# A change to a kernel

A Trainium2 kernel in Tile. Each change is traced through the code before it is run; then its result is given, and at the end why.

## The inputs

From the reference program:

~~~python
D_MODEL = 1024
BATCH = 1
SEQ = 1024
DEPTH = 2
CTX_LEN = 256
GRID_W = 64
N_MIXERS = 2
N_ATTN_LAYERS = (DEPTH + 1) // 2
N_SSD_LAYERS = DEPTH // 2
EPS = 1e-6
ATTN_HEAD_DIM = 64
ATTN_HEADS = D_MODEL // ATTN_HEAD_DIM
ATTN_KV_HEADS = 4
ATTN_GROUP = ATTN_HEADS // ATTN_KV_HEADS
ATTN_WIDTH = ATTN_HEADS * ATTN_HEAD_DIM
ATTN_KV_WIDTH = ATTN_KV_HEADS * ATTN_HEAD_DIM
ATTN_IN = 2 * ATTN_WIDTH + 2 * ATTN_KV_WIDTH
WINDOW = 128
BLOCK = 128
ROPE_BASE = 10000.0
SSD_WIDTH = 2 * D_MODEL
SSD_HEAD_DIM = 64
SSD_HEADS = SSD_WIDTH // SSD_HEAD_DIM
SSD_GROUPS = 8
SSD_HEADS_PER_GROUP = SSD_HEADS // SSD_GROUPS
SSD_STATE = 128
SSD_CONV = 5
SSD_CHUNK = 128
SSD_CONV_DIM = SSD_WIDTH + 2 * SSD_GROUPS * SSD_STATE
SSD_IN = SSD_WIDTH + SSD_CONV_DIM + 2 * SSD_HEADS
kernel_name = "hybrid_swa_ssd_diffusion_prefix"
_drawn_inputs = setup_inputs
def setup_inputs(seed: int = 0) -> dict:
    key = jax.random.key(seed)
    ks = jax.random.split(key, 20)
    f32 = jnp.float32
    nrm = lambda k, shape, s: jax.random.normal(k, shape, f32) * s
    dt0 = jnp.exp(jax.random.uniform(ks[12], (N_SSD_LAYERS, 2, SSD_HEADS), f32,
                                     math.log(1e-3), math.log(1e-1)))
    return {
        'x': nrm(ks[0], (BATCH, SEQ, D_MODEL), 1.0),
        'c': nrm(ks[1], (BATCH, D_MODEL), 1.0),
        'ctx': nrm(ks[2], (BATCH, CTX_LEN, D_MODEL), 1.0),
        'c_ctx': nrm(ks[3], (D_MODEL,), 1.0),
        'w_ada': nrm(ks[4], (DEPTH, D_MODEL, 3 * D_MODEL), 0.5 * D_MODEL ** -0.5),
        'b_ada': nrm(ks[5], (DEPTH, 3 * D_MODEL), 0.02),
        'attn_w_in': nrm(ks[6], (N_ATTN_LAYERS, D_MODEL, ATTN_IN), D_MODEL ** -0.5),
        'attn_sink': nrm(ks[7], (N_ATTN_LAYERS, ATTN_HEADS), 0.5),
        'attn_w_out': nrm(ks[8], (N_ATTN_LAYERS, ATTN_WIDTH, D_MODEL), ATTN_WIDTH ** -0.5),
        'ssd_w_in': nrm(ks[9], (N_SSD_LAYERS, D_MODEL, SSD_IN), D_MODEL ** -0.5),
        'ssd_conv_w': nrm(ks[10], (N_SSD_LAYERS, SSD_CONV, SSD_CONV_DIM), SSD_CONV ** -0.5),
        'ssd_conv_b': nrm(ks[11], (N_SSD_LAYERS, SSD_CONV_DIM), 0.02),
        'ssd_dt_bias': dt0 + jnp.log(-jnp.expm1(-dt0)),
        'ssd_a_log': jnp.log(jax.random.uniform(ks[13], (N_SSD_LAYERS, 2, SSD_HEADS), f32, 1.0, 16.0)),
        'ssd_d': 1.0 + nrm(ks[14], (N_SSD_LAYERS, SSD_HEADS), 0.1),
        'ssd_norm_w': 1.0 + nrm(ks[15], (N_SSD_LAYERS, SSD_WIDTH), 0.1),
        'ssd_w_out': nrm(ks[16], (N_SSD_LAYERS, SSD_WIDTH, D_MODEL), SSD_WIDTH ** -0.5),
        'final_norm_w': 1.0 + nrm(ks[17], (D_MODEL,), 0.1),
    }
def setup_inputs(seed=0):
    import zlib
    import numpy as np
    out = dict(_drawn_inputs(seed))
    spreads = {}
    factors = {'ctx': 3.868, 'attn_sink': 8.0, 'ssd_conv_b': 6.717, 'ssd_d': 4.949}
    for name, (base, spread) in spreads.items():
        noise = np.random.default_rng([zlib.crc32(name.encode()), seed]).standard_normal(out[name].shape)
        drawn = base * np.exp(spread * noise) if base else spread * noise
        out[name] = __import__('jax').numpy.asarray(drawn.astype(out[name].dtype))
    for name, factor in factors.items():
        out[name] = (out[name] * factor).astype(out[name].dtype)
    return out
~~~

## The kernel

This version passes the check below. Parts that the changes do not touch are left out, as marked.

~~~python
from collections import deque
from contextlib import ExitStack
import concourse.bass as bass
import concourse.tile as tile
from concourse import mybir
from concourse._compat import with_exitstack
from concourse.masks import make_identity
F32 = mybir.dt.float32
BF16 = mybir.dt.bfloat16
F32R = mybir.dt.float32r
AF = mybir.ActivationFunctionType
ALU = mybir.AluOpType
PSUM = bass.MemoryType.PSUM
DRAM = bass.MemoryType.DRAM
P = 128
D = 1024
KT = D // P
LAT = 1024
CTX = 256
# ... lines 20 to 27 left out
G = 8
R = 4
HP = 64
NST = 128
NCH = LAT // P
NCC = CTX // P
SW = 2048
BUFS = dict(
    wr=2, wh=2, wl=2, arow=1, rr512=2, sqt=3, ut=3, ar=3, ah=2, al=2,
# ... lines 37 to 43 stand in the diff
AHEAD = 1
PACE = 4
PARTS = 8
SLACK = (0, 0, 0)
QC = 5
TAILP = (3, 7)
N512, N256 = 0.229, 0.120
# ... lines 51 to 58 stand in the diff
        self.q, self.late, self.now, self.lag = deque(), deque(), 0.0, 0.0
    def extend(self, steps):
        self.q.extend(steps)
    append = lambda self, step: self.q.append(step)
    def pop(self):
        if not self.q:
            self.late.popleft()[1]()
            return
        f = self.q.popleft()
        if isinstance(f, tuple):
            self.late.extend((self.now + f[0], x) for x in f[1])
        else:
            f()
    def run(self, cost):
        self.now += cost
        self.lag += cost
        while self.lag >= POST and self.q:
            self.pop()
            self.lag -= POST
        while self.late and self.late[0][0] <= self.now:
            self.late.popleft()[1]()
    def drain(self, n):
        while n and (self.q or self.late):
            self.pop()
# ... lines 83 to 85 left out
class Kernel:
    def __init__(self, ctx, tc, a, dump=None):
        self.ctx, self.tc, self.nc, self.a = ctx, tc, tc.nc, a
        self.dump = dump or {}
        self.n = 0
    def pool(self, name, bufs=1, space=None, ctx=None, side=None):
        kw = {} if side is None else {"side": side}
        if space is not None:
            kw["space"] = space
        if space != DRAM:
            kw["reuse_waits"] = "tile"
        return (ctx or self.ctx).enter_context(self.tc.tile_pool(name=name, bufs=bufs, **kw))
    def t(self, pool, shape, dt, tag, bufs=None):
        self.n += 1
        kw = {"bufs": bufs or BUFS.get(tag, 1)}
        return pool.tile(shape, dt, tag=tag, name=f"{tag}_{self.n}", **kw)
# ... lines 102 to 130 left out
    def load_cond(self, p):
# ... lines 132 to 135 left out
        nc.scalar.activation(th, cc, AF.Tanh, scale=0.5)
        nc.vector.tensor_scalar_mul(cc, cc, 0.5)
        cs = self.csf = t(cp, [P, KT, 2], F32, "cs")
        nc.vector.scalar_tensor_tensor(cs, in0=th, scalar=1.0, in1=cc, op0=ALU.add, op1=ALU.mult)
# ... lines 140 to 146 left out
        st = {}
# ... lines 148 to 155 left out
                    nc.tensor.matmul(st["ps"][32 * j : 32 * j + 32], self.cs[:, k, :], st[j], start=k == 0, stop=k == KT - 1)
# ... lines 157 to 169 left out
    def split_w(self, raw, shape, eng=None, pool=None):
# ... lines 171 to 175 left out
        (eng or nc.vector).tensor_tensor(l, raw, h, op=ALU.subtract)
        return h, l
    def load_w(self, src, kt=KT, cols=P, eng=None, pool=None):
        raw = self.t(self.wp, [P, kt, cols], F32, "wr")
        self.nc.sync.dma_start(raw, src.rearrange("p (k c) -> p k c", k=kt))
        return self.split_w(raw, [P, kt, cols], eng, pool)
    def mm3(self, ps, pairs, first=True, last=True):
# ... lines 183 to 189 left out
    def load_halves(self, src, eng=None):
        return [self.load_w(src[:, e * 512 : (e + 1) * 512], 4, eng=eng) for e in range(2)]
    def proj_h(self, pspool, ws, rH, rL, i, tag="pj", m=P):
        out = []
        for _ in self.proj_g(out, pspool, ws, rH, rL, i, tag, m):
# ... lines 195 to 199 left out
        ps = self.t(pspool, [P, 1024 if tag == "S" else 512], F32, tag)
# ... lines 201 to 208 left out
        ps = self.t(pspool, [P, 512], F32, "pj")
# ... lines 210 to 246 left out
    def layer0(self):
        nc, t, a = self.nc, self.t, self.a
        cps = ExitStack()
        BUFS.update(S=1, pj=6, aps=2, wr=7, qf=2, ql=2, wh=4, wl=4)
# ... lines 251 to 255 left out
        self.cs = t(wvp, [P, KT, 32], F32, "cs32")
# ... lines 257 to 260 left out
        c0 = ExitStack()
# ... lines 262 to 285 left out
        nc, t, ps = self.nc, self.t, self.psA
# ... lines 287 to 290 left out
    def rstd_n(self, pool, pn, n, width, size=512, rout=None, dout=None):
        nc, t, ps = self.nc, self.t, self.psA
# ... lines 293 to 296 left out
        dg = t(*(dout or (pool, [P, 512], F32, "sqt"))).rearrange("p (b n) -> p b n", b=4)[:, :nb]
        nc.vector.tensor_tensor(dg, self.ident.unsqueeze(1).broadcast_to([P, nb, P]), rc.unsqueeze(2).broadcast_to([P, nb, P]), op=ALU.mult)
# ... lines 299 to 303 left out
    def norm0(self, c0, p):
        nc, t, a = self.nc, self.t, self.a
        ps, u, m = self.psA, self.up, self.mod[0]
# ... lines 307 to 315 left out
        def weight(src):
            raw = t(self.wp, [P, 4, P], F32, "wr")
# ... lines 318 to 336 left out
        st = {}
# ... lines 338 to 350 left out
        def spread(i, rc, n):
            nb = n // P
            nc.gpsimd.tensor_tensor(rc[:, :nb], rc[:, :nb], self.mhalf[:, :nb], op=ALU.pow)
            dg = t(p1, [P, 512], F32, "sqt", 2).rearrange("p (b n) -> p b n", b=4)[:, :nb]
# ... lines 355 to 455 left out
        nc.vector.stream_shuffle(b, ps, mask=[(j + 16) % 32 for j in range(32)])
# ... lines 457 to 497 left out
    def qkvg(self, p, wk, wvp):
        nc, t, a = self.nc, self.t, self.a
        ps = self.psA
# ... lines 501 to 535 left out
        def fill(m):
            for f in ada[:m]:
                f()
            del ada[:m]
# ... lines 540 to 551 left out
    def att_front(self, p, x, i, j, b):
        nc, t = self.nc, self.t
        ps = self.psA
# ... lines 555 to 573 left out
        for r in range(R):
            S = t(ps, [P, 1024], F32, "S")
# ... lines 576 to 580 left out
            sm = t(p, [P, 640], F32, "sm")
            nc.vector.tensor_tensor_reduce(out=sm[:, :W], in0=Sv, in1=self.mask[:, m0 : m0 + W], scale=-SCALE, scalar=self.nsink[:, 4 * j + r : 4 * j + r + 1],
                                           op0=ALU.add, op1=ALU.min, accum_out=nm[:, r : r + 1])
            nc.scalar.activation(sm[:, :W], sm[:, :W], AF.Exp, bias=nm[:, r : r + 1], scale=-1.0, accum_out=sums[:, r : r + 1])
            sms.append(sm)
        es = t(p, [P, R], F32, "es")
        nc.gpsimd.tensor_tensor(es, nm, self.sink[:, 4 * j : 4 * j + 4], op=ALU.add)
        nc.scalar.activation(es, es, AF.Exp)
        nc.gpsimd.tensor_tensor(sums, sums, es, op=ALU.add)
        rs = t(p, [P, 2, 2, HD], F32, "rs", 2)
        nc.vector.reciprocal(sums, sums)
        nc.gpsimd.tensor_copy(rs, sums.rearrange("p (x e) -> p e x", e=2).unsqueeze(3).broadcast_to([P, 2, 2, HD]))
        return j, b, i, o, kb, sms, sg, rs
    def att_back(self, p, st, oH, oL, tick):
        nc, t = self.nc, self.t
        ps = self.psA
        j, b, i, o, kb, sms, sg, rs = st
        pv = t(ps, [P, 512], F32, "pv")
        for x, bb in enumerate(kb):
            pt = t(ps, [P, R, P], F32, "pt")
            for r in range(R):
                nc.tensor.transpose(pt[:, r, :], sms[r][:, x * P : (x + 1) * P], self.ident)
            ph = t(p, [P, R * P], F32R, "ph")
            pl = t(p, [P, R * P], F32R, "pl")
            ptf = pt.rearrange("p r n -> p (r n)")
            nc.scalar.copy(ph, ptf)
            nc.vector.tensor_sub(pl, ptf, ph)
            nc.tensor.matmul(pv, self.v[:, bb, j, :], ph, start=x == 0, stop=False)
            mm = nc.tensor.matmul(pv, self.v[:, bb, j, :], pl, start=False, stop=x == len(kb) - 1)
            self.last.append(mm.ins)
            tick()
        pt = t(ps, [P, 512], F32, "pt")
        for e in range(2):
            nc.tensor.transpose(pt[:, e * P : (e + 1) * P], rs[:, e].rearrange("p x d -> p (x d)"), self.ident)
        nc.vector.tensor_mul(sg, sg, pt[:, : 2 * P].rearrange("p (a n) -> p a n", a=2))
        co = t(p, [HD, 512], F32, "co")
        nc.scalar.copy(co, pv[HD:, :])
        ot = t(p, [P, 2, P], F32, "ot")
        for e in range(2):
            nc.vector.tensor_add(ot[e * HD : (e + 1) * HD].rearrange("p a n -> p (a n)"), pv[:HD, e * 256 : (e + 1) * 256], co[:, e * 256 : (e + 1) * 256])
        nc.gpsimd.tensor_tensor(ot, ot, sg, op=ALU.mult)
        oh = oH[i][:, 2 * j : 2 * j + 2, o : o + P]
        nc.scalar.copy(oh, ot)
        nc.gpsimd.tensor_tensor(oL[i][:, 2 * j : 2 * j + 2, o : o + P], ot, oh, op=ALU.subtract)
# ... lines 625 to 631 stand in the diff
        pq = self.pool("qp1", ctx=cq)
        BUFS.update(qf=2, rope_b=1, qh=1, ql=1)
        self.load_rope(pq, 512, 512)
        oH, oL = [None] * 3, [None] * 3
        self.qz = [t(p, [P, R, P], F32R, f"qz{z}") for z in range(2)]
        for z in range(2):
            nc.vector.memset(self.qz[z][(1 - z) * HD : (2 - z) * HD].bitcast(F32), 0.0)
        def qg1(src, out, x):
            w = self.load_halves(a[src][x], nc.gpsimd)
            yield
            pj = []
            yield from self.proj_g(pj, ps, w, self.uH, self.uL, 1, parts=PARTS)
            out(pq, pj[0], x, 1)
        def out_steps(i):
# ... lines 646 to 655 stand in the diff
                nc.sync.dma_start(h1, self.xin(i)[m * P : (m + 1) * P, :])
                out = []
                yield from self.proj_g(out, ps, w, oH, oL, i, "S" if i == 1 and m % 3 else "pj", parts=1 if i == 1 else PARTS)
                pj = out[0]
                nc.vector.scalar_tensor_tensor(h1, in0=pj[:, :n], scalar=self.mod[0][:, 16 + m, c : c + 1], in1=h1, op0=ALU.mult, op1=ALU.add)
                nc.sync.dma_start(self.h_d[m][i], h1)
                if m == 0:
                    st["acc"] = t(p, [P, n], F32, "sqa")
                    nc.scalar.activation(st["acc"], h1, AF.Square)
                else:
                    sq = t(p, [P, n], F32, "ut")
                    nc.scalar.activation(sq, h1, AF.Square)
                    nc.gpsimd.tensor_tensor(st["acc"], st["acc"], sq, op=ALU.add)
            def fin():
                yield
                p = self.po
                r = self.rstd(p, ps, st["acc"], n, D)
                self.alloc_u(i)
                for k in range(KT):
                    if i == 1:
                        h = st[k]
                    else:
                        h = t(p, [P, n], F32, "h1")
                        nc.sync.dma_start(h, self.h_d[k][i])
                    self.modulate(1, h, r, i, k)
            return [lambda m=m: one(m) for m in range(KT)] + [fin]
        pr = [lambda x=x: qg1("wq", self.q_out, x) for x in range(8)] + [lambda x=x: qg1("wg", self.g_out, x) for x in range(8)]
        fill = {2: pr[:QC], 0: pr[QC:], 1: out_steps(2) + out_steps(0)}
        total = {2: QC * PARTS, 0: (16 - QC) * PARTS, 1: 16 * PARTS + 2}
# ... lines 685 to 688 left out
        self.last = []
        cur = nxt = None
        def tick(flush=False):
            nonlocal cur, nxt
            seen[i] += 1
            while done[i] < (total[i] if flush else min(total[i], -(-total[i] * seen[i] // count[i]))):
                with self.tc.high_priority(offset=-300), self.tc.issue_after(self.last[max(-len(self.last), -PACE)]):
                    if cur is None:
                        cur = nxt or fill[i].pop(0)()
# ... lines 698 to 705 stand in the diff
                done[i] += 1
        pend = [self.att_front(p, x, *units[x]) for x in range(AHEAD)]
        for x, (i, j, b) in enumerate(units):
            if oH[i] is None:
                if i == 1:
                    i = 0
                    tick(True)
                    i = 1
                    cq.close()
                    self.po = self.pool("op", ctx=c0)
# ... lines 716 to 718 left out
            if x + AHEAD < len(units):
                pend.append(self.att_front(p, x + AHEAD, *units[x + AHEAD]))
            self.att_back(p, pend.pop(0), oH, oL, tick)
        tick(True)
        ckv.close()
        self.cf = ExitStack()
        self.pf = self.pool("front", ctx=self.cf, side="right")
        self.cdt = ExitStack()
# ... lines 727 to 734 stand in the diff
            for i, (s, n) in enumerate(TT):
                self.dump_split("u1", self.uH[i], self.uL[i], i, n, s)
    def layer1(self, c0):
        with ExitStack() as c1:
            self.ssd(c1)
    def ssd_consts(self, p):
        nc, t, a = self.nc, self.t, self.a
        ps = self.psA
        NT = NCH + NCC
# ... lines 744 to 750 left out
        self.nw = t(p, [P, 16], F32, "nw")
        nc.sync.dma_start(self.nw, a["norm_w"])
        self.dsk = t(p, [P, 32], F32, "dsk")
        nc.sync.dma_start(self.dsk, a["ssd_d"].broadcast_to([P, 32]))
        self.half = t(p, [P, 1], F32, "half")
        nc.vector.memset(self.half, -0.5)
# ... lines 757 to 764 stand in the diff
        nc.vector.memset(self.before, 1)
        nc.gpsimd.affine_select(out=self.before, in_=self.before, pattern=[[-1, P]], compare_op=ALU.is_gt, fill=0, base=0, channel_multiplier=1)
        eal_d = t(dr, [1, 64, NT], F32, "eald")
        q = self.pdt
        wr = t(self.wp, [P, KT, P], F32, "wr")[:, :, :64]
        nc.sync.dma_start(wr, a["w_dt"].rearrange("p (k c) -> p k c", k=KT))
        wh = t(q, [P, KT, 64], F32R, "wdth")
        nc.scalar.copy(wh, wr)
# ... lines 773 to 778 left out
        nc.scalar.activation(al, al, AF.Exp)
# ... lines 780 to 787 left out
        for i in (2, 0, 1):
            n = TT[i][1]
            pj = self.proj(ps, (wh, wl), i, tag="psX", m=64)
            nc.scalar.activation(dts[:, where[i] : where[i] + n], pj[:64, :n], AF.Identity, bias=db)
        for lo, n, chunks in ((0, 768, (0, 1, 2, 3, 8, 9)), (768, 512, (4, 5, 6, 7))):
            nb = n // P
            dt = dts[:, lo : lo + n]
            if lo:
                q = self.pool("dtp2", ctx=self.cdt, side="right")
            w1, w2, w3 = [t(q, [64, n], F32, x) for x in ("w1", "w2", "w3")]
            nc.vector.scalar_tensor_tensor(w1, in0=dt, scalar=-1.0, in1=dt, op0=ALU.mult, op1=ALU.min)
            nc.scalar.activation(w1, w1, AF.Exp)
# ... lines 800 to 803 left out
            nc.scalar.activation(w3, w2, AF.Exp, scale=-1.0)
            nc.vector.tensor_mul(w1, w1, w3)
            nc.vector.tensor_add(w1, w1, w2)
            nc.vector.scalar_tensor_tensor(dt, in0=dt, scalar=0.0, in1=w1, op0=ALU.max, op1=ALU.add)
# ... lines 808 to 811 left out
            nc.vector.tensor_scalar(out=da, in0=dt, scalar1=al, scalar2=None, op0=ALU.mult)
            acs = w3
            nc.vector.tensor_tensor_scan(out=acs[:32], data0=keep[:32, :n], data1=da[:32], initial=0.0, op0=ALU.mult, op1=ALU.add)
            nc.vector.tensor_tensor_scan(out=acs[32:, ::-1], data0=keep[32:, :n][:, ::-1], data1=da[32:, ::-1], initial=0.0, op0=ALU.mult, op1=ALU.add)
# ... lines 816 to 821 left out
            nc.scalar.activation(et, tot, AF.Exp)
# ... lines 823 to 827 left out
            nc.vector.tensor_sub(dd.rearrange("p (c n) -> p c n", n=P), tot.unsqueeze(2).broadcast_to([64, nb, P]), av)
            nc.scalar.activation(dd, dd, AF.Exp)
            nc.vector.tensor_mul(dd, dd, dt)
            nc.scalar.activation(acs, acs, AF.Exp)
            for b, c in enumerate(chunks):
                sl = slice(b * P, (b + 1) * P)
                pt = t(ps, [P, 256], F32, "psX")
                nc.tensor.transpose(pt[:, 0:64], dd[:, sl], self.ident[:64, :64])
                nc.scalar.copy(self.dtdec[:, c, :], pt[:, 0:64])
                if c < NCH:
                    nc.tensor.transpose(pt[:, 64:128], acs[:, sl], self.ident[:64, :64])
                    nc.tensor.transpose(pt[:, 128:192], dt[:, sl], self.ident[:64, :64])
# ... lines 840 to 847 stand in the diff
        steps = [lambda: nc.scalar.activation(acc[:, lo:hi], raw[:, lo:hi], AF.Identity, scale=self.cw[:, x, 2:3], bias=self.cb[:, x : x + 1])]
        def tap(j):
            a, b = max(lo, 2 - j), min(hi, n + 2 - j)
            nc.vector.scalar_tensor_tensor(acc[:, a:b], in0=raw[:, a + j - 2 : b + j - 2], scalar=self.cw[:, x, j : j + 1], in1=acc[:, a:b], op0=ALU.mult, op1=ALU.add)
        return steps + [lambda j=j: tap(j) for j in (0, 1, 3, 4)]
    def silu(self, raw, acc):
# ... lines 854 to 859 stand in the diff
        uH, uL = self.uH, self.uL
        def weights(src, kt, cols):
            w = {}
            raw = t(self.wp, [P, kt, cols], F32, "wr")
            nc.sync.dma_start(raw, src.rearrange("p (k c) -> p k c", k=kt))
            def high():
                w["h"] = t(self.wp, [P, kt, cols], F32R, "wh")
                nc.scalar.copy(w["h"], raw)
            def low():
                w["l"] = t(self.wp, [P, kt, cols], F32R, "wl")
                nc.vector.tensor_sub(w["l"], raw, w["h"])
            w["steps"] = [high, low]
            return w
        def need(w):
            while "l" not in w:
                post.pop()
# ... lines 876 to 879 left out
        def natural(raw, acc, dst, o, n):
            steps = []
            def tr(lo, hi):
                for x in range(lo, hi):
                    nc.tensor.transpose(raw[:, x * P : (x + 1) * P], acc[:, x * P : (x + 1) * P], self.ident)
            def ev(d, lo, hi):
                nc.scalar.copy(d[:, :, o : o + P], raw[:, lo * P : hi * P].rearrange("p (c n) -> p c n", n=P))
            for d, lo, hi in dst:
                steps.append(lambda lo=lo, hi=hi: tr(lo, hi))
                steps.append(lambda d=d, lo=lo, hi=hi: ev(d, lo, hi))
            return [(LATE, steps)]
        tiles = [(16 + g, "bT"), (2 * g, 0), (2 * g + 1, 1), (24 + g, "cT")]
        st["xn"] = [t(p, [P, 4, R * HP], F32, "xn4") for _ in range(2)] + [t(p, [P, NCC, R * HP], F32, "xn2")]
        st["bn"] = [t(p, [P, 4, NST], F32, "bn4") for _ in range(2)] + [t(p, [P, NCC, NST], F32, "bn2")]
        st["sz"] = []
        loads = [wx(x) for x, _ in tiles] + [wz(0), wz(1)]
        w = first or loads[0]()
        if first is None:
            post.extend(w["steps"])
        for n, (x, kind) in enumerate(tiles):
            need(w)
            cur, w = w, loads[n + 1]()
            nat = {"bT": ("bn", 0), 0: ("xn", 0), 1: ("xn", P)}.get(kind)
            wh, wl = cur["h"], cur["l"]
            if nat:
                raw = t(ps, [P, 512], F32, "psD")[:, :CTX]
                for k in range(KT):
                    for y, (l, r) in enumerate(((wh, uH), (wh, uL), (wl, uH))):
                        nc.tensor.matmul(raw, l[:, k, :], r[2][:, k, :], start=k + y == 0, stop=k == KT - 1 and y == 2)
# ... lines 909 to 914 stand in the diff
                for y, (l, r) in enumerate(((wh, uH), (wh, uL), (wl, uH))):
                    for i in range(2):
                        nc.tensor.matmul(raw[:, 512 * i : 512 * i + 512], l[:, k, :], r[i][:, k, :], start=k + y == 0, stop=k == KT - 1 and y == 2)
                        yield N512
                if k == 3:
                    post.extend(w["steps"])
            post.extend(self.taps(x, raw, acc, 0, LAT, LAT) + self.silu(raw, acc))
            if nat:
                post.extend(natural(raw, acc, [(st[nat[0]][i], 4 * i, 4 * i + 4) for i in range(2)], nat[1], 8))
            def done(kind=kind, acc=acc):
                st[kind] = acc
            post.append((LATE, [done]) if nat else done)
        need(w)
        w0, w = w, loads[5]()
        post.extend(w["steps"])
        for i in range(2):
            pj = t(ps, [P, 4, 256], F32, "pj2")
            for q in range(2):
                ww = (w0, w)[q]
                need(ww)
                for c in range(4):
                    for k in range(4):
                        u, v = uH[i][:, 4 * q + k, c * P : (c + 1) * P], uL[i][:, 4 * q + k, c * P : (c + 1) * P]
                        for y, (l, r) in enumerate(((u, ww["h"]), (u, ww["l"]), (v, ww["h"]))):
                            nc.tensor.matmul(pj[:, c], l, r[:, k, :], start=c % 2 + q + k + y == 0, stop=c % 2 == 1 and q == 1 and k == 3 and y == 2)
                            yield N256
                if i == 1 and q == 0 and g + 1 < G:
                    st["next"] = weights(a["w_x"][16 + g + 1], KT, P)
                    post.extend(st["next"]["steps"])
            sz = t(p, [P, 4, 256], F32, "sz")
            def tanh(sz=sz, pj=pj):
                nc.scalar.activation(sz, pj, AF.Tanh, scale=0.5)
            def prod(sz=sz, pj=pj):
                nc.vector.scalar_tensor_tensor(sz, in0=sz, scalar=1.0, in1=pj, op0=ALU.add, op1=ALU.mult)
                st["sz"] += [sz[:, x] for x in range(4)]
            post.extend([tanh, prod])
    def ssd(self, c0):
        nc, t, a = self.nc, self.t, self.a
        ps = self.psA
        self.uN_d = [t(self.dr, [2, P, P * NCH], F32, f"uN{g}") for g in range(G)]
        self.wp = self.pool("ws", ctx=c0)
        self.ssd_consts(self.pool("ssdc", ctx=c0))
# ... lines 957 to 959 left out
        ps2 = self.pool("scan", ctx=c0)
        ys = []
# ... lines 962 to 965 left out
        def hd(d, g):
            return slice(32 * d + 4 * g, 32 * d + 4 * g + 4)
        def X(st, c):
            return st["xn"][c // 4][:, c % 4, :]
        def B(st, c):
            return st["bn"][c // 4][:, c % 4, :]
        def xweight(st, g, c, d):
            xw = t(ps2, [P, R, HP], F32, "xw")
            nc.gpsimd.tensor_tensor(xw, X(st, c).rearrange("p (r h) -> p r h", r=R),
                                    self.dtdec[:, c, hd(d, g)].unsqueeze(2).broadcast_to([P, R, HP]), op=ALU.mult)
            return xw
        def decay(hn, h, g, c, d):
            nc.gpsimd.tensor_tensor(hn, h, self.eal[:, hd(d, g), c].unsqueeze(2).broadcast_to([P, R, HP]), op=ALU.mult)
        def flat(x):
            return x.rearrange("p r h -> p (r h)")
        def states(g, st):
            st["hb"] = {}
            jobs = [(0, 8), (0, 9), (1, 9), (1, 8)] + [(1, c) for c in range(NCH - 1, 0, -1)]
            xw = {}
            h = None
            for n, (d, c) in enumerate(jobs):
                if n == 0:
                    xw[0] = xweight(st, g, c, d)
                    yield
                if n + 1 < len(jobs):
                    xw[n + 1] = xweight(st, g, jobs[n + 1][1], jobs[n + 1][0])
                s = t(ps, [P, 512], F32, "psD")[:, :256]
                nc.tensor.matmul(s, B(st, c), flat(xw.pop(n)), start=True, stop=True)
                sv = s.rearrange("p (r h) -> p r h", r=R)
                if n in (0, 2):
                    h = t(ps2, [P, R, HP], F32, "hx")
                    nc.scalar.copy(h, sv)
                else:
                    if n == 1:
                        hn = t(ps2, [P, R, HP], F32, "hf0")
                    else:
                        o = NCH - 1 if n == 3 else c - 1
                        hn = t(ps2, [P, R, HP], F32, f"hb{o if g % 2 == 0 else NCH - 1 - o}")
                    decay(hn, h, g, c, d)
                    nc.vector.tensor_add(hn, hn, sv)
                    if n == 1:
                        st["hf"] = hn
# ... lines 1008 to 1101 stand in the diff
            post.run(cost)
            done += cost
            if 1 in st and chain is None:
                chain = states(0, st)
                mark = done
            if chain is not None and done - mark > 1.6:
                next(chain, None)
                mark = done
# ... lines 1110 to 1157 stand in the diff
        nc, t, a = self.nc, self.t, self.a
        ps = self.psA
        BUFS.update(oraw=4)
        fw = t(self.cp, [P, KT], F32, "fw")
        nc.sync.dma_start(fw, a["final_w"])
        h, pair, prev = {}, {}, {}
        def weights(m, k0, k1):
            w = []
            for e in range(2):
                lo, hi = max(k0, 8 * e), min(k1, 8 * e + 8)
                if lo < hi:
                    wh, wl = self.load_w(a["w_so"][m, e][:, (lo - 8 * e) * P : (hi - 8 * e) * P], hi - lo)
# ... lines 1170 to 1182 left out
        def square(m, s, n, hm, first, dve):
            if first:
                self.acc = t(*{0: (sp, [P, n], F32, "xn2"), 512: (sp, [P, n], F32, "bn2"), 768: (sc, [P, n], F32, "xs")}[s])
                nc.scalar.activation(self.acc, hm, AF.Square)
            else:
                sq = t(sp, [P, 512], F32, "bn4")[:, :n]
                nc.scalar.activation(sq, hm, AF.Square)
                (nc.vector if dve else nc.gpsimd).tensor_tensor(self.acc, self.acc, sq, op=ALU.add)
        def tail(s, n, h, r, k, m0):
            for m in range(m0, m0 + k):
                if k > 1 and m in TAILP:
                    nc.gpsimd.tensor_tensor(h[m], h[m], r, op=ALU.mult)
                    nc.scalar.activation(h[m], h[m], AF.Copy, scale=fw[:, m : m + 1])
                else:
                    nc.vector.scalar_tensor_tensor(h[m], in0=h[m], scalar=fw[:, m : m + 1], in1=r, op0=ALU.mult, op1=ALU.mult)
            src = h[m0] if k == 1 else pair[m0][:, :, s - 512 : s - 512 + n]
            dst = a["out"][m0 * P : (m0 + k) * P, s : s + n]
            nc.sync.dma_start(dst if k == 1 else dst.rearrange("(a p) n -> p a n", p=P), src)
# ... lines 1201 to 1208 left out
        def load():
            if len(ws) < len(pairs):
                raw = t(self.wp, [P, 2, 512], F32, "wr")
# ... lines 1212 to 1242 left out
        for _ in range(2):
# ... lines 1244 to 1326 left out
def body(ctx, tc, a, dump=None):
# ... lines 1328 to 1368 left out
    d["wo"] = tiles(i["attn_w_out"][0][perm])
# ... lines 1370 to 1403 left out
~~~

## The check

Each version is built for the chip and then run in the instruction-level simulator with its race detector on. The run must end, and the outputs must be finite and agree with the reference within bounds. A version can fail by a data race, a semaphore race, a deadlock, NaN or inf, wrong values, a read of memory that it has not written, or a refusal by the build. The simulator fills memory that was never written with NaN and refuses most reads of bytes that still belong to an earlier tile. Tile gives a tile its slot at its first write; tiles of one tag take their slots in the order in which the code first writes them, while other ready work may be reordered; a deadlock over slots is found when the kernel is built. The race detector takes semaphore waits and drains, with what follows from them, as order. Queue order serves between TensorE's matmuls and transposes, except in the row-tile case below; on another engine it does not order a compute instruction's write after an earlier compute instruction's read, whatever the distance. It also counts as data races, when nothing orders them, two engines on one PSUM bank and 32-partition quadrant, reads included; two matmuls from different row tiles of one tiling mode into one bank and quadrant; and two Pool instructions in which different Q7 cores both read or both write the same 16 partitions, the cores being counted from each operand's start partition. A wait on an engine's compute instruction covers its earlier compute instructions. Most reads of SBUF or PSUM bytes last written under another tensor's name are refused, padding included.

## Change 1, to the kernel above

~~~diff
--- before.py
+++ after.py
@@ -37,7 +37,7 @@
     pj=1, S=2, pt=2, pv=1,
     rope_b=2, qf=3, qh=3, ql=2, kHH=2, kLL=2, qs=2, sgt=2, sm=7, mx=2, nm=2, es=2, sums=2, ph=2, pl=2, co=1, ot=2,
     oraw=3, h1=2, h1k=8, wada=8, sqa=1,
-    cacc=2, cctx=1, bT=2, cT=2, xn4=4, xn2=1, bn4=4, bn2=1, sz=2, xw=2, hf=2, hx=2, fd=2, bd=1, y2=1, xs=1, uT=2, pj2=2, psX=3, sk=2, dg=2,
+    cacc=2, cctx=1, bT=2, cT=2, xn4=4, xn2=1, bn4=4, bn2=1, sz=2, xw=2, hf=2, hx=2, fd=2, bd=2, y2=1, xs=1, uT=2, pj2=2, psX=3, sk=2, dg=2,
 )
 VLAST = 0
 G0 = 6
@@ -51,8 +51,9 @@
 FRONT = 4 * 48 * N512 + 3 * 24 * N256 + 8 * 24 * N256
 OUT = 4 * 30 * 3 * N512
 POST = 0.5
-LATE = 3.0
-SEGS = (1.5, 2.0, 2.0, 2.2, 2.2)
+LATE = 6.0
+BD = 2
+SEGS = (2.6, 2.4, 2.2, 2.25)
 _STOP = None
 class Queue:
     def __init__(self):
@@ -625,7 +626,7 @@
     def attention(self, c0, ckv):
         nc, t, a = self.nc, self.t, self.a
         ps = self.psA
-        p = self.pool("att", ctx=c0)
+        p = self.pa = self.pool("att", ctx=c0)
         BUFS.update(wr=2, wh=3, wl=3, sqt=2)
         self.wp = self.pool("wo", ctx=c0)
         cq = ExitStack()
@@ -646,10 +647,20 @@
             s, n = TT[i]
             c = 0 if i < 2 else 1
             st = {}
+            def late_half(m):
+                raw = t(self.pa, [P, 4, P], F32, "ph")
+                nc.sync.dma_start(raw, a["wo"][m][:, 512:].rearrange("p (k c) -> p k c", k=4))
+                h, l = [t(self.pa, [P, 640], F32R, "sm")[:, :512].rearrange("p (k c) -> p k c", k=4) for _ in range(2)]
+                nc.scalar.copy(h, raw)
+                nc.gpsimd.tensor_tensor(l, raw, h, op=ALU.subtract)
+                return h, l
             def one(m):
+                if i == 1:
+                    w = [self.load_w(a["wo"][m][:, :512], 4, eng=nc.gpsimd), late_half(m)]
+                else:
+                    w = self.load_halves(a["wo"][m], nc.gpsimd)
+                yield
                 p = self.po
-                w = self.load_halves(a["wo"][m], nc.gpsimd)
-                yield
                 h1 = t(self.o1, [P, n], F32, "h1k") if i == 1 else t(p, [P, n], F32, "h1")
                 if i == 1:
                     st[m] = h1
@@ -698,8 +709,9 @@
                         if nxt is None:
                             next(cur)
                         nxt = None
-                        if fill[i]:
-                            nxt = fill[i].pop(0)()
+                        src = next((fill[y] for y in (2, 0, 1)[(2, 0, 1).index(i) :] if fill[y]), None)
+                        if src:
+                            nxt = src.pop(0)()
                             next(nxt)
                     if next(cur, "end") == "end":
                         cur = None
@@ -727,8 +739,14 @@
         self.pdt = self.pool("dtp", ctx=self.cdt, side="right")
         with ExitStack() as c1:
             self.o1 = self.pool("o1", ctx=c1, side="right")
-            for f in out_steps(1):
-                for _ in f():
+            steps = [f() for f in out_steps(1)]
+            ahead = 2
+            for x in steps[:ahead]:
+                next(x)
+            for n, x in enumerate(steps):
+                if n + ahead < len(steps) - 1:
+                    next(steps[n + ahead])
+                for _ in x:
                     pass
         BUFS.update(wr=2, wh=2, wl=2)
         if "u1" in self.dump:
@@ -757,8 +775,7 @@
         self.eacs = t(p, [P, NCH, 64], F32, "eacs")
         self.dtdec = t(p, [P, NT, 64], F32, "dtdec")
         self.dtb = t(p, [P, NCH, 32], F32, "dtb")
-        self.vf = t(p, [P, NCH, 32], F32, "vf")
-        self.vo = t(p, [P, NCH, 32], F32, "vo")
+        self.vv = t(p, [P, NCH, 64], F32, "vv")
         self.eal = t(p, [P, 64, NT], F32, "eal")
         self.acs_d = t(dr, [1, 64, LAT], F32, "acs")
         self.before = t(p, [P, P], mybir.dt.int32, "before")
@@ -840,8 +857,7 @@
                     nc.scalar.copy(self.eacs[:, c, :], pt[:, 64:128])
                     nc.scalar.copy(self.dtb[:, c, :], pt[:, 160:192])
                     nc.tensor.transpose(pt[:, 192:256], ln[:, sl], self.ident[:64, :64])
-                    nc.scalar.copy(self.vf[:, c, :], pt[:, 192:224])
-                    nc.vector.tensor_sub(self.vo[:, c, :], pt[:, 224:256], self.vf[:, c, :])
+                    nc.scalar.copy(self.vv[:, c, :], pt[:, 192:256])
         nc.sync.dma_start(self.eal, eal_d.broadcast_to([P, 64, NT]))
     def taps(self, x, raw, acc, lo, hi, n):
         nc = self.nc
@@ -854,6 +870,15 @@
         nc = self.nc
         return [lambda: nc.scalar.activation(raw, acc, AF.Tanh),
                 lambda: nc.vector.scalar_tensor_tensor(acc, in0=raw, scalar=1.0, in1=acc, op0=ALU.add, op1=ALU.mult)]
+    def pin(self, first):
+        traced = self.nc.cur_bb.bb.instructions
+        start = next(k for k in reversed(range(len(traced))) if traced[k] is first) + 1
+        last = None
+        for i in traced[start:]:
+            if i.engine == mybir.EngineType.PE:
+                if last is not None:
+                    self.tc.add_manual_dep(i, last.name, mybir.DependencyInfo(mybir.DependencyClass.NoSync, mybir.DependencyReason.DATA), reason="pin")
+                last = i
     def front(self, g, st, post, first=None):
         nc, t, a = self.nc, self.t, self.a
         ps, p, pf = self.psA, self.ps_, self.pf
@@ -909,6 +934,8 @@
                         yield N256
                 acc = t(pf, [P, CTX], F32, "cctx")
                 post.extend(self.taps(x, raw, acc, 0, CTX, CTX) + self.silu(raw, acc) + natural(raw, acc, [(st[nat[0]][2], 0, 2)], nat[1], 2))
+                if kind == 1:
+                    post.append((LATE, [lambda: st.setdefault("ctx", True)]))
             raw = t(ps, [P, LAT], F32, "pj2")
             acc = t(pf, [P, LAT], F32, "cacc") if nat and kind != "bT" else t(p, [P, LAT], F32, kind)
             for k in range(KT):
@@ -1008,94 +1035,94 @@
                     else:
                         st["hb"][o] = h = hn
                 yield
-        fwd, bwd = {}, {}
+        rows = {}
         def load_rows(n, d):
             if n < G * NCH:
                 g, c = divmod(n, NCH)
-                x = (fwd, bwd)[d][n] = t(ps2, [P, R, P], F32, ("fd", "bd")[d])
+                x = rows[n, d] = t(ps2, [P, R, P], F32, ("fd", "bd")[d])
                 nc.sync.dma_start(x, self.acs_d[:, hd(d, g), c * P : (c + 1) * P].broadcast_to([P, R, P]))
-        def offset(n):
-            g, c = divmod(n, NCH)
-            nc.gpsimd.tensor_tensor(bwd[n], bwd[n], self.vo[:, c, 4 * g : 4 * g + 4].unsqueeze(2).broadcast_to([P, R, P]), op=ALU.add)
         def decays(n):
             g, c = divmod(n, NCH)
-            x = fwd.pop(n)
-            nc.vector.copy_predicated(x, self.before.unsqueeze(1).broadcast_to([P, R, P]), bwd.pop(n))
-            for r in range(R):
-                nc.scalar.activation(x[:, r], x[:, r], AF.Exp, bias=self.vf[:, c, 4 * g + r : 4 * g + r + 1])
-            load_rows(n + 1, 1)
+            x, y = [rows.pop((n, d)) for d in range(2)]
+            for d, z in enumerate((x, y)):
+                for r in range(R):
+                    q = 32 * d + 4 * g + r
+                    nc.scalar.activation(z[:, r], z[:, r], AF.Exp, bias=self.vv[:, c, q : q + 1])
+            nc.vector.copy_predicated(x, self.before.unsqueeze(1).broadcast_to([P, R, P]), y)
+            load_rows(n + BD, 1)
             return x
-        def slot(n, st, M, fill, tick, last):
+        def scores(n, st, cur):
             g, c = divmod(n, NCH)
             cs = slice(c * P, (c + 1) * P)
-            xc = X(st, c).rearrange("p (r h) -> p r h", r=R)
             pcb = t(ps, [P, 512], F32, "psX")[:, :P]
             nc.tensor.matmul(pcb, st["bT"][:, cs], st["cT"][:, cs], start=True, stop=True)
-            po = t(ps, [P, 512], F32, "psX")
-            nc.tensor.matmul(po[:, :256], st["cT"][:, cs], flat(st["hf"]), start=True, stop=True)
-            nc.tensor.matmul(po[:, 256:], st["cT"][:, cs], flat(st["hb"][c]), start=True, stop=True)
+            M = cur["M"]
             nc.vector.tensor_tensor(M, M, pcb.unsqueeze(1).broadcast_to([P, R, P]), op=ALU.mult)
-            if c < NCH - 1:
-                S = t(ps, [P, 512], F32, "psX")
-                hn = t(ps2, [P, R, HP], F32, "hf")
-                decay(hn, st["hf"], g, c, 0)
-                nc.tensor.matmul(S[:, :256], B(st, c), flat(st["xw"]), start=True, stop=True)
-                nc.vector.tensor_add(hn, hn, S[:, :256].rearrange("p (r h) -> p r h", r=R))
-                st["hf"] = hn
-            y2 = t(ps2, [P, 2, R, HP], F32, "y2")
-            nc.vector.tensor_tensor(y2, po.rearrange("p (d r h) -> p d r h", d=2, r=R),
-                                    self.eacs[:, c, :].rearrange("p (d q) -> p d q", d=2)[:, :, 4 * g : 4 * g + 4].unsqueeze(3).broadcast_to([P, 2, R, HP]), op=ALU.mult)
-            fill(0)
-            xs = t(ps2, [P, R, HP], F32, "xs")
+            xs = cur["xs"] = t(ps2, [P, R, HP], F32, "xs")
             dg = t(ps2, [P, 1], F32, "dg")
             nc.vector.tensor_tensor_reduce(out=flat(xs)[:, :P], in0=pcb, in1=self.ident, scale=1.0, scalar=0.0, op0=ALU.mult, op1=ALU.add, accum_out=dg)
             sk = t(ps2, [P, R], F32, "sk")
             nc.vector.scalar_tensor_tensor(sk, in0=self.dtb[:, c, 4 * g : 4 * g + 4], scalar=dg, in1=self.dsk[:, 4 * g : 4 * g + 4], op0=ALU.mult, op1=ALU.add)
+            xc = X(st, c).rearrange("p (r h) -> p r h", r=R)
+            nc.gpsimd.tensor_tensor(xs, xc, sk.unsqueeze(2).broadcast_to([P, R, HP]), op=ALU.mult)
+        def inter(n, st, cur):
+            g, c = divmod(n, NCH)
+            cs = slice(c * P, (c + 1) * P)
+            po = t(ps, [P, 512], F32, "psX")
+            nc.tensor.matmul(po[:, :256], st["cT"][:, cs], flat(cur["hf"]), start=True, stop=True)
+            nc.tensor.matmul(po[:, 256:], st["cT"][:, cs], flat(st["hb"][c]), start=True, stop=True)
+            y2 = cur["y2"] = t(ps2, [P, 2, R, HP], F32, "y2")
+            nc.vector.tensor_tensor(y2, po.rearrange("p (d r h) -> p d r h", d=2, r=R),
+                                    self.eacs[:, c, :].rearrange("p (d q) -> p d q", d=2)[:, :, 4 * g : 4 * g + 4].unsqueeze(3).broadcast_to([P, 2, R, HP]), op=ALU.mult)
+            yv = ys[n % 2][:, :256].rearrange("p (r h) -> p r h", r=R)
+            nc.gpsimd.tensor_tensor(yv, y2[:, 0], y2[:, 1], op=ALU.add)
+            nc.gpsimd.tensor_tensor(yv, yv, cur["xs"], op=ALU.add)
+        def state(n, st, cur):
+            g, c = divmod(n, NCH)
+            cur["hf"] = st["hf"]
+            if c < NCH - 1:
+                xw = xweight(st, g, c, 0)
+                S = t(ps, [P, 512], F32, "psX")
+                hn = t(ps2, [P, R, HP], F32, "hf")
+                decay(hn, st["hf"], g, c, 0)
+                yield
+                nc.tensor.matmul(S[:, :256], B(st, c), flat(xw), start=True, stop=True)
+                nc.vector.tensor_add(hn, hn, S[:, :256].rearrange("p (r h) -> p r h", r=R))
+                st["hf"] = hn
+            yield
+        def diagonal(n, st, cur):
+            c = n % NCH
+            yd = t(ps, [P, 512], F32, "psX")
+            for r in range(R):
+                nc.tensor.matmul(yd[:, r * HP : (r + 1) * HP], cur["M"][:, r], X(st, c)[:, r * HP : (r + 1) * HP], start=True, stop=True)
             y = ys[n % 2]
             yf = y[:, :256]
             yv = yf.rearrange("p (r h) -> p r h", r=R)
-            nc.gpsimd.tensor_tensor(xs, xc, sk.unsqueeze(2).broadcast_to([P, R, HP]), op=ALU.mult)
-            nc.gpsimd.tensor_tensor(yv, y2[:, 0], y2[:, 1], op=ALU.add)
-            nc.gpsimd.tensor_tensor(yv, yv, xs, op=ALU.add)
-            yd = t(ps, [P, 512], F32, "psX")
-            for r in range(R):
-                nc.tensor.matmul(yd[:, r * HP : (r + 1) * HP], M[:, r], X(st, c)[:, r * HP : (r + 1) * HP], start=True, stop=True)
-            if self.tail is not None:
-                self.tail(t(ps, [P, 512], F32, "psX"))
-            fill(1)
-            load_rows(n + 2, 0)
-            nM = None
-            if n + 1 < G * NCH:
-                offset(n + 1)
             nc.vector.tensor_add(yv, yv, yd[:, :256].rearrange("p (r h) -> p r h", r=R))
             nc.vector.tensor_mul(yf, yf, st["sz"][c])
             ss = t(ps2, [P, 1], F32, "ss", 2)
-            nc.scalar.activation(y2.rearrange("p d r h -> p (d r h)")[:, :257], y[:, :257], AF.Square, scale=1.0 / 16.0, accum_out=ss)
+            nc.scalar.activation(cur["y2"].rearrange("p d r h -> p (d r h)")[:, :257], y[:, :257], AF.Square, scale=1.0 / 16.0, accum_out=ss)
             nc.gpsimd.tensor_tensor(ss, ss, self.half, op=ALU.pow)
-            fill(2)
-            if n + 1 < G * NCH:
-                nM = decays(n + 1)
+            return ss
+        def finish(n, ss):
+            g, c = divmod(n, NCH)
+            cs = slice(c * P, (c + 1) * P)
+            yf = ys[n % 2][:, :256]
             nc.scalar.activation(yf, yf, AF.Copy, scale=ss)
-            if c < NCH - 2:
-                st["xw"] = xweight(st, g, c + 1, 0)
-            tick()
-            fill(3)
-            tick()
-            fill(4)
-            tick()
-            def tail(pt):
+            def tail():
+                pt = t(ps, [P, 512], F32, "psX")
                 uT = t(ps2, [P, 2, P], F32, "uT")
                 for e in range(2):
                     nc.tensor.transpose(pt[:, e * P : (e + 1) * P], yf[:, e * P : (e + 1) * P], self.ident)
                     nc.scalar.activation(uT[:, e], pt[:, e * P : (e + 1) * P], AF.Copy, scale=self.nw[:, 2 * g + e : 2 * g + e + 1])
                 nc.sync.dma_start(self.uN_d[g][:, :, cs].rearrange("e p n -> p e n"), uT)
-            self.tail = tail
-            return nM
+            return tail
         post = Queue()
         st = {}
-        load_rows(0, 0)
-        load_rows(0, 1)
-        load_rows(1, 0)
+        for n in range(2):
+            load_rows(n, 0)
+        for n in range(BD):
+            load_rows(n, 1)
         done = 0.0
         chain = None
         for cost in self.front(0, st, post):
@@ -1110,48 +1137,80 @@
         post.flush()
         for _ in chain:
             pass
-        offset(0)
-        M = decays(0)
-        st["xw"] = xweight(st, 0, 0, 0)
-        self.tail = None
+        cur = {"M": decays(0)}
+        scores(0, st, cur)
+        for _ in state(0, st, cur):
+            pass
+        inter(0, st, cur)
+        tail = None
+        traced = nc.cur_bb.bb.instructions
+        first = traced[-1]
         with ExitStack():
             for g in range(G):
                 nst = {}
                 if g < G - 1:
                     work, total = self.front(g + 1, nst, post, st.get("next")), FRONT
                 else:
+                    self.pin(first)
                     cf.close()
                     post.flush()
                     work, total = self.ssd_out(self.pool("out", ctx=c0, side="right"), [(p, [P, 2, 512], F32, "xn4")] * 4, p, ps2, post), OUT * 0.85
-                spent = 0.0
+                spent = mark = steps = 0.0
                 chain = None
                 def run(until):
-                    nonlocal spent
+                    nonlocal spent, mark, steps, chain
                     while spent < until:
                         cost = next(work, None)
                         if cost is None:
                             return
                         spent += cost
                         post.run(cost)
-                def tick():
-                    nonlocal chain
-                    if g < G - 1 and 1 in nst:
-                        chain = chain or states(g + 1, nst)
-                        next(chain, None)
+                        if g < G - 1 and "ctx" in nst:
+                            chain = chain or states(g + 1, nst)
+                            if spent - mark > (1.6 if steps < 5 else 2.6) and (steps < 5 or 1 in nst):
+                                next(chain, None)
+                                steps += 1
+                                mark = spent
                 for c in range(NCH):
+                    n = g * NCH + c
                     def fill(x):
                         run(total * (c + sum(SEGS[: x + 1]) / sum(SEGS)) / NCH)
-                    M = slot(g * NCH + c, st, M, fill, tick, g == G - 1)
+                    ss = diagonal(n, st, cur)
+                    if tail:
+                        tail()
+                    load_rows(n + 2, 0)
+                    if n + 1 < G * NCH:
+                        cur = {"M": decays(n + 1)}
+                    tail = finish(n, ss)
+                    fill(0)
+                    if n + 1 == G * NCH:
+                        run(total * (c + 1) / NCH)
+                        break
+                    if c == NCH - 1:
+                        while not all(x in nst for x in ("bT", "cT", 1)) or not nst["sz"]:
+                            post.pop()
+                        st = nst
+                    scores(n + 1, st, cur)
+                    fill(1)
+                    if c < NCH - 1:
+                        fs = state(n + 1, st, cur)
+                        next(fs)
+                        inter(n + 1, st, cur)
+                        fill(2)
+                        for _ in fs:
+                            pass
+                    else:
+                        fs = state(n + 1, st, cur)
+                        next(fs)
+                        fill(2)
+                        for _ in chain:
+                            pass
+                        next(fs)
+                        inter(n + 1, st, cur)
+                    fill(3)
                 if g < G - 1:
                     run(1e9)
-                    while 1 not in nst or not nst["sz"]:
-                        post.pop()
-                    chain = chain or states(g + 1, nst)
-                    for _ in chain:
-                        pass
-                    nst["xw"] = xweight(nst, g + 1, 0, 0)
-                    st = nst
-            self.tail(t(ps, [P, 512], F32, "psX"))
+            tail()
         for _ in work:
             pass
     def ssd_out(self, p, spare, sp, sc, post):
~~~

### Trace

1. Hunks in order.
 - `bd=2`: one more slot of [P,4,128] F32 (2 KiB per partition).
 - `LATE` 3.0 to 6.0, new `BD`, four `SEGS`: pacing of traced work.
 - `self.pa`: a name for pool "att".
 - `late_half` and `one`: for i == 1 the second half of `wo` goes through tags "ph" and "sm"; `p = self.po` moves below the yield.
 - `tick`: prefetch may take from the next list in order 2, 0, 1.
 - `steps`, `ahead = 2`: prefetch in the last output projection.
 - `vv` [P,8,64] replaces `vf` and `vo`.
 - `pin`: NoSync edges between PE instructions.
 - `front`: a "ctx" marker.
 - `ssd`: `slot` is split into `scores`, `inter`, `state`, `diagonal`, `finish`; the `states` chain now starts on "ctx".

2. `late_half`: does a tag run out? At trip n, steps n, n+1, n+2 hold weights. "sm" needs 6 of 7; "wh" and "wl" hold one each per step, 3 of 3; raw "ph" is freed by its two readers. Trip 0 fetches step 2, trip 5 fetches step 7, and `n + ahead < len(steps) - 1` leaves `fin` (index 8) to its own loop. [P,4,P] F32 and [P,640] F32R fit the tags' 2048 and 2560 bytes. The split runs on ScalarE and GpSimd in SBUF, where both may write. This closes.

3. `tick` prefetch: can a step of list 1 touch `self.po` before it exists? The prefetch runs to the first yield, which comes after `load_halves` from `self.wp`; `p = self.po` stands below it. `cq.close()` frees "qp1", which no prefetched step has used. `cur = nxt or ...` takes the carried step. Nothing found.

4. `vv`: columns 192:256 of `pt` hold `ln` transposed for 64 rows; q = 32*d + 4*g + r reaches 63. Every chunk c < 8 is copied before `decays(0)`. Before the change one exponent was taken after the select; now `AF.Exp` runs over both rows and then `copy_predicated` selects. Where s > l the forward exponent is a positive sum and may reach +inf for strongly decaying heads. `before` is 1 exactly where s > l, so those entries are overwritten by `y`; the unselected entries of `y` are not copied. An inf may stand in a temporary but none is left in `x` after `copy_predicated`. The check as worded asks for finite outputs.

5. fd and bd slots: rows 0 and 1 are loaded at the start. `M` of n lives until `diagonal(n)`, after which `load_rows(n + 2, 0)` takes its fd slot. `load_rows(n + BD, 1)` follows the predicated copy that frees bd. At n = 62 and 63 the guard `n < G * NCH` stops the loads. Closed.

6. y2=1 and xs=1: `scores(n+1)` writes xs after `inter(n)` read it; `inter(n+1)` writes y2 after the Square of `diagonal(n)`. psX tiles are each evacuated in code order. Where `state` holds one xw slot and `chain` uses the other, each chain matmul frees its slot and the next xw waits for it. No cycle appears.

7. Chain start: does each `next(chain)` read only what is traced already? The gate is `if spent - mark > (1.6 if steps < 5 else 2.6) and (steps < 5 or 1 in nst)`, once "ctx" is in `nst`. Five calls may therefore run before key 1 exists.
 Jobs are (0,8), (0,9), (1,9), (1,8), (1,7), and so on.
 Call 1: xw[0], chunk 8, and the extra yield.
 Call 2 (n=0): prefetch xw[1], chunk 9.
 Call 3 (n=1): prefetch xw[2], chunk 9.
 Call 4 (n=2): prefetch xw[3], chunk 8.
 Call 5 (n=3): `xw[n + 1] = xweight(st, g, jobs[n + 1][1], jobs[n + 1][0])` is job (1,7), so X(st,7) = `st["xn"][1][:, 3, :]`, all 256 columns of a latent tile.
 The marker "ctx" vouches for chunks 8 and 9 only.

8. Who writes that tile? Columns 0:128 come from `ev` of kind 0, columns 128:256 from `ev` of kind 1 with o = P, inside `natural(...)`, deferred by LATE. Could kind 1's `ev` still be traced before call 5? Let T0 be the end of kind 1's 24 context matmuls.
 Prompt queue: the "ctx" tuple is popped at about T0 and due at T0+6. `mark` is 0, so call 1 is immediate. The next four come after at least 7*0.229 = 1.603 each, so call 5 falls at about T0+12.4.
 Kind 1's latent matmuls cost 48*0.229 = 10.99, and only then are taps, silu and `natural` posted. Their tuple falls due no earlier than T0+11+6 = T0+17.
 Slow queue: with no saved lag, about 4 leftovers and 9 new items at 0.5 each put "ctx" near T0+12.5 and call 5 near T0+19. The latent tuple's 8 items then use the lag saved while the queue was empty, and it is due near T0+17.5.

9. Does a later line force the order? The loop `while not all(x in nst ...)` stands at c == NCH - 1 and does not guard call 5; `1 in nst` is tested only from steps = 5 on. Tile derives dependencies from traced accesses, so a reader traced before the writer has no producer to wait for. In the first loop group (g = 0, chain of group 1), xn4 has 4 slots and group 0 took 2. Group 1's second tile has its first write from kind 0 at about T0+3, into a slot whose columns 128:256 of chunk 3 nothing has written under that name. The Pool multiply of `xweight` reads them.

10. Start-up differs: the chain for group 0 waits for `1 in st`, so group 0 is sound; the fault starts with group 1 and repeats in every later group, where the slot holds an older tile's bytes.

11. `pin`: the edges follow trace order on PE and are NoSync, so alone they order nothing against trace order. The added `load_rows` are DRAM reads of `acs_d`, written in `ssd_consts`. Neither gives a finding.

12. Weighing: the prefetch at call 5 follows from the costs and the gate for every schedule, since it is fixed in trace order. The transient inf of step 4 is masked and ranks lower, though a finite check on intermediates would meet it sooner. The forecast is a read of bytes of the xn4 tile that were never written.

Verdict before the run: it reads memory that it has not written, or goes out of bounds (chance of passing: 9 in 100).

### Result

The version produced NaN or inf.

~~~text
NonfiniteError: dt.float32@fd_2181_8947_set+256:[[512, 128], [1, 128]]_acted has 693 nonfinite elements, 4.229736328125%
~~~

## Trying a fix

Step 4 found this overflow: `fd_2181` is `x`, offset 256 is its slice r = 2, and 693 of 128*128 exponentials are nonfinite, 4.2297 percent. Let both biased rows meet `copy_predicated` before `AF.Exp`. Step 7's premature fifth call is real too; its gate is mended.

~~~diff
--- before.py
+++ after.py
@@ -1046,8 +1046,8 @@
             x, y = [rows.pop((n, d)) for d in range(2)]
             for d, z in enumerate((x, y)):
-                for r in range(R):
-                    q = 32 * d + 4 * g + r
-                    nc.scalar.activation(z[:, r], z[:, r], AF.Exp, bias=self.vv[:, c, q : q + 1])
+                q = 32 * d + 4 * g
+                nc.gpsimd.tensor_tensor(z, z, self.vv[:, c, q : q + R].unsqueeze(2).broadcast_to([P, R, P]), op=ALU.add)
             nc.vector.copy_predicated(x, self.before.unsqueeze(1).broadcast_to([P, R, P]), y)
+            nc.scalar.activation(x, x, AF.Exp)
             load_rows(n + BD, 1)
             return x
@@ -1168,5 +1168,5 @@
                         if g < G - 1 and "ctx" in nst:
                             chain = chain or states(g + 1, nst)
-                            if spent - mark > (1.6 if steps < 5 else 2.6) and (steps < 5 or 1 in nst):
+                            if spent - mark > (1.6 if steps < 5 else 2.6) and (steps < 4 or 1 in nst):
                                 next(chain, None)
                                 steps += 1
~~~

Only selected causal exponents now reach `AF.Exp`, as before the change, and `vv` and the two-deep bd rows stay. Call 5 waits for key 1, set after both writers of the chunk 7 tile. No tile is added. The longer hold of one xw slot leaves the other rotating, and each chain matmul frees its own slot. The remaining risk is a slot deadlock or a race in the new scan order that the first message hid. Chance of passing: 80 in 100.

The patched version passed the check.

The run confirms that the patched version passes; it was not run on a chip. The patch cures the overflow, because the wrong-sign argument is no longer exponentiated. It puts Pool adds back, two per chunk in `decays` where the kernel before the change had one in `offset`, and holds the fifth call back until key 1. That gate, changed in the same try, was not tested alone, so "is real too" rests on the trace's arithmetic. Capping each biased argument before `AF.Exp` would be another place to mend.

## Why change 1 failed

The deciding rule comes from the check and its message: an inf that an activation writes on the way counts (`_acted`), although `copy_predicated` overwrites it before anything reads `M`. Before the change the select came first, so the wrong-sign argument was replaced before Exp ran. On a chip the failing code also overwrites those entries before `M` is read, so this inf by itself likely does no harm there.

The trace in hindsight. The forecast was wrong: a read of unwritten bytes was expected, but the run stopped on inf. Step 4 had the real cause. The slip lies in resting on the words "The check as worded asks for finite outputs": the check does ask that, but it also lists "NaN or inf" as a failure of its own, and the run shows that an inf that an activation writes on the way counts. Step 12 repeats the slip in "ranks lower".

Steps 7 and 8 recount correctly that call 5 is traced before the write of kind 1. No run shows that fault by itself, because the inf came first. The patched version has `steps < 4`, so its call 5 needs `1 in nst`.

To carry over. When a change moves an exponential ahead of the select that masked its argument, check the range of the masked-out side, because an overflow there fails a check that looks at intermediate values.
